# A change to a kernel

A Trainium2 kernel in raw Bass. Each change is traced through the code before it is run; then its result is given, and at the end why.

## The inputs

From the reference program:

~~~python
D_MODEL = 1024
BATCH = 1
SEQ = 512
DEPTH = 1
CTX_LEN = 256
GRID_W = 64
N_MOD = 6
POOL_WINDOWS = (2, 4, 8, 16)
N_POOL_GROUPS = len(POOL_WINDOWS)
POOL_GROUP_DIM = D_MODEL // 8
D_POOL = N_POOL_GROUPS * POOL_GROUP_DIM
HEAD_DIM = 64
N_HEADS = D_MODEL // HEAD_DIM
D_RWKV = N_HEADS * HEAD_DIM
N_DIR = 2
LORA_W = 64
LORA_A = 64
LORA_G = 128
SHORT_CONV = 3
D_CONV = 3 * D_RWKV + N_DIR * LORA_W + N_DIR * LORA_A + LORA_G
N_BRANCHES = 2
D_IN = D_POOL + D_CONV + N_BRANCHES * D_MODEL
GN_EPS = 64e-5
RMS_EPS = 1e-6
DECAY_OFFSET = 0.5
N_GROUPS = 4
EXPERTS_PER_GROUP = 8
N_EXPERTS = N_GROUPS * EXPERTS_PER_GROUP
TOP_K = 2
D_EXPERT = D_MODEL // 4
kernel_name = 'hybrid_pool_rwkv7_hmoe_dit'
_drawn_inputs = setup_inputs
def setup_inputs(seed: int = 0) -> dict:
    key = jax.random.key(seed)
    ks = iter(jax.random.split(key, 40))
    L = DEPTH
    def nrm(shape, scale):
        return jax.random.normal(next(ks), shape, jnp.float32) * scale
    conv_base = jnp.array([0.25, 0.5, 0.25], jnp.float32)[None, :, None]
    return {
        'x': nrm((BATCH, SEQ, D_MODEL), 1.0),
        'c': nrm((BATCH, D_MODEL), 1.0),
        'ctx': nrm((BATCH, CTX_LEN, D_MODEL), 1.0),
        'c_ctx': nrm((D_MODEL,), 1.0),
        'ada_w': nrm((L, D_MODEL, N_MOD * D_MODEL), 0.5 * D_MODEL ** -0.5),
        'ada_b': nrm((L, N_MOD * D_MODEL), 0.02),
        'norm_gains': 1.0 + nrm((L, 4, D_MODEL), 0.05),
        'w_in': nrm((L, D_MODEL, D_IN), D_MODEL ** -0.5),
        'conv_w': conv_base + nrm((L, SHORT_CONV, D_CONV), 0.05),
        'pool_w': nrm((L, N_POOL_GROUPS, POOL_GROUP_DIM, POOL_GROUP_DIM), POOL_GROUP_DIM ** -0.5),
        'pool_scale': 1.0 + nrm((L, D_POOL), 0.05),
        'pool_proj': nrm((L, D_POOL, D_MODEL), D_POOL ** -0.5),
        'w0': jax.random.uniform(next(ks), (L, N_DIR, D_RWKV), jnp.float32, -6.0, 0.0),
        'w2': nrm((L, N_DIR, LORA_W, D_RWKV), 0.1),
        'a0': nrm((L, N_DIR, D_RWKV), 0.5),
        'a2': nrm((L, N_DIR, LORA_A, D_RWKV), 0.1),
        'g2': nrm((L, LORA_G, D_RWKV), LORA_G ** -0.5),
        'k_k': 0.85 + nrm((L, D_RWKV), 0.05),
        'k_a': 1.0 + nrm((L, D_RWKV), 0.05),
        'r_k': nrm((L, N_HEADS, HEAD_DIM), 0.1),
        'lnx_w': 1.0 + nrm((L, D_RWKV), 0.05),
        'lnx_b': nrm((L, D_RWKV), 0.02),
        'rwkv_proj': nrm((L, D_RWKV, D_MODEL), D_RWKV ** -0.5),
        'w_out': nrm((L, D_MODEL, D_MODEL), D_MODEL ** -0.5),
        'router_group_w': nrm((L, D_MODEL, N_GROUPS), D_MODEL ** -0.5),
        'router_group_b': nrm((L, N_GROUPS), 0.01),
        'router_expert_w': nrm((L, D_MODEL, N_EXPERTS), D_MODEL ** -0.5),
        'router_expert_b': nrm((L, N_EXPERTS), 0.01),
        'expert_w_gate': nrm((L, N_EXPERTS, D_MODEL, D_EXPERT), D_MODEL ** -0.5),
        'expert_w_up': nrm((L, N_EXPERTS, D_MODEL, D_EXPERT), D_MODEL ** -0.5),
        'expert_w_down': nrm((L, N_EXPERTS, D_EXPERT, D_MODEL), D_EXPERT ** -0.5),
    }
def setup_inputs(seed=0):
    import zlib
    import numpy as np
    out = dict(_drawn_inputs(seed))
    spreads = {}
    factors = {'lnx_b': 3.52}
    for name, (base, spread) in spreads.items():
        noise = np.random.default_rng([zlib.crc32(name.encode()), seed]).standard_normal(out[name].shape)
        drawn = base * np.exp(spread * noise) if base else spread * noise
        out[name] = __import__('jax').numpy.asarray(drawn.astype(out[name].dtype))
    for name, factor in factors.items():
        out[name] = (out[name] * factor).astype(out[name].dtype)
    return out
~~~

## The kernel

This version passes the check below. Parts that the changes do not touch are left out, as marked.

~~~python
from contextlib import ExitStack
import concourse.bass as bass
import numpy as np
from concourse import mybir
F32 = mybir.dt.float32
U32 = mybir.dt.uint32
I32 = mybir.dt.int32
ALU = mybir.AluOpType
ACT = mybir.ActivationFunctionType
AX = mybir.AxisListType
ds = bass.ds
P = 128
D = 1024
KT = D // P
SEQ, CTX = 512, 256
TOK = CTX + SEQ
HD = 64
C = 64
CTX_CHUNKS, LAT_CHUNKS = CTX // C, SEQ // C
CHUNKS = CTX_CHUNKS + LAT_CHUNKS
# ... lines 21 to 28 left out
(P_CR, P_CK, P_CV, P_W0, P_A0, P_KK, P_KA, P_RK) = (0, 3, 6, 9, 11, 13, 14, 15)
# ... lines 30 to 35 left out
def mask_table():
    r, c = np.arange(P)[:, None], np.arange(P)[None, :]
    same = (r // HD) == (c // HD)
    t = {"ident": r == c, "heads": same, "before": r < c, "ones": r + c >= 0, "eye": r % HD == c % HD,
         "both": np.where(c < HD, r % HD < c % HD, r % HD <= c % HD),
         "both_back": np.where(c < HD, r % HD > c % HD, r % HD >= c % HD)}
    for b in (1, 2, 4, 8, 16):
        low = (r % HD // (2 * b) == c % HD // (2 * b)) & (r // b % 2 == 1) & (c // b % 2 == 0)
        t[f"level{b}"], t[f"level{b}_back"] = low, low.T
# ... lines 45 to 58 left out
def flat(ap, at, n):
    names = "abcdefg"[:len(ap.shape)]
    return ap.rearrange(f"{' '.join(names)} -> ({' '.join(names)})")[ds(at, n)]
class Order:
    def __init__(self, sem, names):
        self.sem, self.names = sem, names
        self.at = {n: k + 1 + len(names) for k, n in enumerate(names)}
        self.next = 0
    def start(self, engine):
        engine.sem_inc(self.sem, len(self.names))
    def done(self, name, ins):
        assert self.names[self.next % len(self.names)] == name, (name, self.names[self.next % len(self.names)])
        self.next += 1
        ins.then_inc(self.sem, 1)
    def value(self, name, i=0, back=0):
        return i * len(self.names) + (self.at[name] - back * len(self.names))
def begin(nc, g, I, lr_w, lr_loaded):
    NT, NF, H = TOK // P, 2 * D // 512, 32
    with ExitStack() as ctx:
        sb = lambda n, s, d=F32: ctx.enter_context(nc.sbuf_tensor(n, s, d))
        sem = lambda n: ctx.enter_context(nc.semaphore(n))
        xs, st = g["space"].rearrange("p (t n) -> p t n", n=D), sb("x_stat", [P, 4, NT])
        spare = g["bonus"][:, :, :].rearrange("p k t -> p (k t)")
        xn, sq = spare[:, 0:2 * D].rearrange("p (u n) -> p u n", u=2), spare[:, 2 * D:3 * D]
        rows = spare[:, 3 * D:4 * D].rearrange("p (q n) -> p q n", q=NF // 2)
        cvec, sig, both = sb("cvec", [P, 2, KT]), sb("csig", [P, 2, KT]), sb("csilu", [P, 2, KT])
# ... lines 85 to 94 left out
        with nc.Block() as block:
            @block.sync
            def _(sp):
                sp.dma_start(cvec[:, :, :], I["cvecs"]).then_inc(c_loaded, 16)
                for t in range(NT):
                    src = I["ctx"][t * P:t * P + P, :] if t < CTX // P else I["x"][(t - 2) * P:(t - 1) * P, :]
                    sp.dma_start(xs[:, t, :], src).then_inc(x_loaded[t], 16)
# ... lines 102 to 108 left out
            def _(act):
# ... lines 110 to 125 left out
                for k in range(KT):
                    part = hT[:, k, 0:CTX]
                    act.activation(part, part, ACT.Identity, scale=mod[:, KT + k, 1:2], bias=mod[:, k, 1:2])
            @block.vector
            def _(dve):
# ... lines 131 to 134 left out
                for h in range(2):
                    dve.tensor_copy(lhs[:, :, h * H:h * H + H], both[:, h, :].unsqueeze(2).to_broadcast([P, KT, H]))
# ... lines 137 to 154 left out
                gain = g["chan"][:, 0:KT].unsqueeze(2).to_broadcast([P, KT, 2])
# ... lines 156 to 158 left out
                for k in range(KT):
                    part = hT[:, k, CTX:TOK]
                    dve.tensor_scalar(part, part, mod[:, KT + k, 0:1], mod[:, k, 0:1], ALU.mult, ALU.add)
# ... lines 162 to 187 left out
def low_rank_inputs(nc, g, I, w, wl, first_loads):
    with ExitStack() as ctx:
        sb = lambda n, s, d=F32: ctx.enter_context(nc.sbuf_tensor(n, s, d))
        sem = lambda n: ctx.enter_context(nc.semaphore(n))
# ... lines 192 to 195 left out
        with nc.Block() as block:
# ... lines 197 to 200 left out
            def _(pe):
                pe.wait_ge(wl, 16)
                for j in range(3):
                    for part, (a, n) in enumerate(((CTX, SEQ), (0, CTX))):
                        if j == 2 and part == 1:
                            continue
                        for k in range(KT):
                            last = pe.matmul(ps[j][part][:, 0:n], w[:, j, k, :], hT[:, k, a:a + n], start=(k == 0), stop=(k == KT - 1))
                    last.then_inc(mm, 1)
            @block.vector
            def _(dve):
                for j in range(3):
                    dve.wait_ge(mm, j + 1)
                    tap = lambda q: chan[:, 16 + 3 * j + q:17 + 3 * j + q]
                    for part, (a, n) in enumerate(((CTX, SEQ), (0, CTX))):
                        if j == 2 and part == 1:
                            continue
                        s = ps[j][part]
                        dve.tensor_scalar(y[:, j, a:a + n], s[:, 0:n], tap(1), None, ALU.mult)
                        dve.drain()
                        dve.scalar_tensor_tensor(out=y[:, j, a + 1:a + n], in0=s[:, 0:n - 1], scalar=tap(0), in1=y[:, j, a + 1:a + n], op0=ALU.mult, op1=ALU.add)
                        dve.drain()
                        dve.scalar_tensor_tensor(out=y[:, j, a:a + n - 1], in0=s[:, 1:n], scalar=tap(2), in1=y[:, j, a:a + n - 1], op0=ALU.mult, op1=ALU.add)
# ... lines 224 to 227 left out
            def _(act):
# ... lines 229 to 231 left out
                act.activation(xg[:, :], y[:, 2, CTX:TOK], ACT.Sigmoid)
# ... lines 233 to 235 left out
def prepare(nc, g, I, w, par, wload):
    with ExitStack() as ctx:
        sb = lambda n, s, d=F32: ctx.enter_context(nc.sbuf_tensor(n, s, d))
        sem = lambda n: ctx.enter_context(nc.semaphore(n))
        rk = sb("pr_rk", [P, P])
        r, k, v = sb("pr_r", [P, TOK]), sb("pr_k", [P, TOK]), sb("pr_v", [P, TOK])
        kraw, ksq, kk = sb("pr_kraw", [P, TOK]), sb("pr_ksq", [P, TOK]), sb("pr_kk", [P, TOK])
        norm = sb("pr_norm", [P, TOK])
        s_dec, rates = sb("pr_s", [P, 2, TOK]), sb("pr_rate", [P, 2, 2, TOK])
        reset = sb("pr_reset", [P, 2, CHUNKS, C])
        cum = sb("pr_cum", [P, 2, TOK])
        e_ins, e_outs = (sb(f"pr_e{j}", [P, 2, TOK]) for j in range(2))
        kd, bb = sb("pr_kd", [P, 2, TOK]), sb("pr_bb", [P, TOK])
        LATE_K = 2 * TOK // 512
        k_ka, k_rest = g["space"][:, 0:TOK], g["space"][:, TOK:2 * TOK]
        rkd = sb("pr_rkd", [P, SEQ])
        KR = sb("pr_KR", [P, 2, CHUNKS, 2, C])
# ... lines 253 to 269 stand in the diff
        low_rank = {"a": (1, g["xa"], (PAIR[1], PAIR[0])), "w": (0, g["xw"], (PAIR[0], PAIR[1]))}
        mixed = {"k": (1, k, B_K, B_KC, P_CK), "r": (0, r, B_R, None, P_CR), "v": (2, v, B_V, B_VC, P_CV)}
        def body(u):
            return w[:, u, :].rearrange("p (j n) -> p j n", n=P), lambda q: par[:, u, q:q + 1]
        with nc.Block() as block:
            @block.sync
            def _(sp):
                sp.sem_inc(vstored, 16)
                for d in range(2):
                    sp.sem_inc(stored[d], 32)
                def store(m, mt):
# ... lines 281 to 310 stand in the diff
            @block.tensor
            def _(pe):
                pe_o.start(pe)
                with pe.Fori(0, KT // 2) as i:
                    for u in range(2):
                        wv, pr = body(u)
                        m = i * 2 + u
                        pe.wait_ge(wload[u], (i + 1) * 32)
                        def project(name):
# ... lines 320 to 325 stand in the diff
                            pe_o.done(name, last)
                        def low(name):
                            maps, src, pairs = low_rank[name]
                            for part, (a, n) in enumerate(parts):
                                for d in range(2):
                                    h = slice(HD * d, HD * d + HD)
# ... lines 332 to 359 stand in the diff
            @block.scalar
            def _(act):
                act_o.start(act)
                with act.Fori(0, KT // 2) as i:
                    for u in range(2):
                        wv, pr = body(u)
                        m = i * 2 + u
                        act.wait_ge(wload[u], (i + 1) * 32)
                        def tap(name, used):
                            _j, y, b, bc, q = mixed[name]
                            act.wait_ge(dve_s, dve_o.value(used, m, 1))
                            if name == "v":
                                act.wait_ge(vstored, (m + 1) * 16)
                            act.wait_ge(pe_s, pe_o.value(name, m))
                            last = act.activation(y[:, lat], b[:, :], ACT.Copy, scale=pr(q + 1))
                            if bc is not None:
                                last = act.activation(y[:, 0:CTX], bc[:, 0:CTX], ACT.Copy, scale=pr(q + 1))
                            act_o.done(f"tap_{name}", last)
                        def sig(name):
                            d = int(name[1])
                            pair = low_rank[name[0]][2][d]
                            y, p0 = (rate, P_A0 + d) if name[0] == "a" else (s_dec, P_W0 + d)
                            act.wait_ge(pe_s, pe_o.value(name, m))
                            for part, (a, n) in enumerate(parts):
                                last = act.activation(y[:, d, a:a + n], pair[part][:, 0:n], ACT.Sigmoid, bias=pr(p0))
                            act_o.done(f"sig_{name}", last)
                        rate = rates[:, u, :, :]
# ... lines 387 to 407 stand in the diff
            @block.gpsimd
            def _(pool):
                pool_o.start(pool)
                with pool.Fori(0, KT // 2) as i:
                    for u in range(2):
                        m = i * 2 + u
                        rate = rates[:, u, :, :]
                        pool.wait_ge(dve_s, dve_o.value("kraw", m))
                        for d in range(2):
                            pool.wait_ge(act_s, act_o.value(f"sig_a{d}", m))
                            pool.tensor_tensor(kd[:, d, :], rate[:, d, :], k_ka[:, :], ALU.mult)
                            pool.drain()
                            pool_o.done(f"kd{d}", pool.tensor_tensor(kd[:, d, :], kd[:, d, :], k_rest[:, :], ALU.add))
            @block.vector
            def _(dve):
                dve_o.start(dve)
                dve.memset(reset[:, :, :, :], 1.0)
                dve.memset(KR[:, :, 0:CTX_CHUNKS, 1, :], 0.0)
                dve.drain()
                dve.memset(reset[:, 0, :, 0:1], 0.0)
                dve.memset(reset[:, 1, :, C - 1:C], 0.0)
                dve.drain()
                dve.memset(g["small"][:, 0:1], GN_EPS)
                dve.memset(g["small"][:, 1:2], RMS_EPS)
                dve.tensor_scalar(g["mean_w"], g["mask"]("heads"), 1.0 / HD, None, ALU.mult)
                with dve.Fori(0, KT // 2) as i:
                    for u in range(2):
                        wv, pr = body(u)
                        m = i * 2 + u
                        mreg = dve.snap(i * 2 + u)
# ... lines 438 to 450 stand in the diff
                                for s, a, n in todo:
                                    dst = y[:, a + 1:a + n] if tap == 0 else y[:, a:a + n - 1]
                                    src = s[:, 0:n - 1] if tap == 0 else s[:, 1:n]
                                    last = dve.scalar_tensor_tensor(out=dst, in0=src, scalar=pr(q + tap), in1=dst, op0=ALU.mult, op1=ALU.add)
# ... lines 455 to 478 stand in the diff
                            chunks = lambda x: x.rearrange("p (c t) -> p c t", t=C)
                            e_in, e_out = e_ins[:, d, :], e_outs[:, d, :]
                            later, sooner, end = ((slice(1, C), slice(0, C - 1), slice(0, 1)), (slice(0, C - 1), slice(1, C), slice(C - 1, C)))[d]
                            dve.drain()
                            dve.scalar_tensor_tensor(out=bb[:, :], in0=kk[:, :], scalar=-1.0, in1=rate[:, d, :], op0=ALU.mult, op1=ALU.mult)
                            dve.wait_ge(act_s, act_o.value(f"exp{d}", m))
                            dve.wait_ge(stored[d], (m + 1) * 32)
                            dve.tensor_tensor(KR[:, d, :, 0, later], chunks(kk[:, :])[:, :, later], chunks(e_in[:, :])[:, :, sooner], ALU.mult)
                            dve.tensor_copy(KR[:, d, :, 0, end], chunks(kk[:, :])[:, :, end])
                            dve.tensor_tensor(KR[:, d, CTX_CHUNKS:, 1, :], chunks(r[:, lat]), chunks(e_in[:, lat]), ALU.mult)
                            dve.tensor_copy(g["decay_end"][:, d, :, ds(mreg, 1)], chunks(e_in[:, :])[:, :, (C - 1) * (1 - d):(C - 1) * (1 - d) + 1])
# ... lines 490 to 495 stand in the diff
        k, n = i - 1, i + 1
        two = lambda s, j: [(s, j, 0), (s, j, 1)]
        front = lambda s: two(s, i) if 0 <= i < CHUNKS else []
        back = lambda s: two(s, k) if k >= 0 and (s != "Y" or k >= CTX_CHUNKS) and (s != "S" or k < CHUNKS - 1) else []
        ahead = lambda s: two(s, n) if n < CHUNKS else []
        rows_of = lambda *parts: [("Z", n, part) for part in parts] if n < CHUNKS else []
        out += front("G2") + front("Tr1") + front("Vt") + back("P")[0:1] + front("X2") + back("P")[1:2]
        out += front("G4") + front("Tr2") + back("XTr") + front("X4") + back("U")
        out += front("G8") + front("Tr4") + back("Y") + front("X8") + back("S") + rows_of(0, 1)
        out += front("G16") + front("Tr8") + rows_of(2) + front("X16") + rows_of(3)
        out += front("G32") + front("Tr16") + ahead("BKt") + front("X32")
    return out
def recurrence(nc, g):
# ... lines 509 to 511 left out
    unit_at = {x: n for n, x in enumerate(UNITS)}
    pe_at = {x: n + 1 for n, x in enumerate(UNITS)}
# ... lines 514 to 527 left out
    act_at = {x: n + 1 for n, x in enumerate(by_act)}
    dve_at = {x: n + 1 for n, x in enumerate(by_dve)}
# ... lines 530 to 535 left out
    with ExitStack() as ctx:
        sem = lambda nm: ctx.enter_context(nc.semaphore(nm))
        sb = lambda nm, s: ctx.enter_context(nc.sbuf_tensor(f"rc_{nm}", [P, 2] + s, F32))
        two = lambda nm, s: [sb(f"{nm}{u}", s) for u in range(2)]
        KR, Z, UV, BKt = two("KR", [KT, 2, C]), two("Z", [2, KT, 2 * C]), two("UV", [KT, 2, C]), two("BKt", [KT, 2, C])
        yc = [ctx.enter_context(nc.sbuf_tensor(f"rc_yc{u}", [P, Q, 2, C], F32)) for u in range(2)]
        BK, V, S = sb("BK", [KT, 2, C]), sb("V", [KT, C]), sb("S", [KT, C])
# ... lines 543 to 545 left out
        bank = ctx.enter_context(nc.psum_tensor("rc_ps", [P, 4, 2, 512], F32))
        kr_loaded, bk_loaded, v_loaded = [sem("rc_kr0"), sem("rc_kr1")], sem("rc_bk"), sem("rc_v")
        pe_s, act_s, dve_s, eye_s, clear_s, masked_s = sem("rc_pe"), sem("rc_act"), sem("rc_dve"), sem("rc_eye"), sem("rc_clear"), sem("rc_masked")
        state_s = sem("rc_state")
        y_stored = [sem("rc_y_stored0"), sem("rc_y_stored1")]
        eyes = g["mask"]("eye")[:, 0:C].unsqueeze(1).to_broadcast([P, 2 * KT, C])
# ... lines 552 to 555 left out
        def slot(stage, i, d):
            return bank[:, unit_at[(stage, i, d)] % 4, :, :]
        with nc.Block() as block:
            @block.sync
            def _(sp):
                NY = P * KT * C
                def load_pairs(dst, src, i, sem_):
                    for d in range(2):
                        sp.dma_start(dst[:, d, :, :, :].rearrange("p i b t -> p (i b t)"),
                                     src[d, chunk_of(d, i)].rearrange("p i n -> p (i n)")).then_inc(sem_, 16)
# ... lines 566 to 568 left out
                def store(i):
                    sp.wait_ge(dve_s, dve_at[("Y", i, 0)])
                    at = (chunk_of(0, i) - CTX_CHUNKS) * NY
                    sp.dma_start(g["y_chunks"][0:1, at:at + NY].rearrange("a (p n) -> (a p) n", p=P),
                                 yc[i % 2][:, :, :, :].rearrange("p q s t -> p (q s t)")).then_inc(y_stored[i % 2], 16)
                load_pairs(BK, g["bk_dram"], 0, bk_loaded)
                load_pairs(KR[0], g["kr_dram"], 0, kr_loaded[0])
                load_v(0)
                load_pairs(KR[1], g["kr_dram"], 1, kr_loaded[1])
                for i in range(1, CHUNKS + 1):
                    if i < CHUNKS:
                        sp.wait_ge(pe_s, pe_at[("BKt", i - 1, 1)])
                        load_pairs(BK, g["bk_dram"], i, bk_loaded)
                        sp.wait_ge(pe_s, pe_at[("Vt", i - 1, 1)])
                        load_v(i)
                    if i >= 2 and i < CHUNKS:
                        sp.wait_ge(pe_s, pe_at[("P", i - 2, 1)])
                        load_pairs(KR[i % 2], g["kr_dram"], i, kr_loaded[i % 2])
                    if i - 2 >= CTX_CHUNKS:
                        store(i - 2)
                store(CHUNKS - 1)
# ... lines 590 to 592 left out
            def _(pe):
                def wait_read(stage, i, d):
                    name = ("P out" if i >= CTX_CHUNKS else "P state") if stage == "P" else stage
                    if (name, i, d) in act_at:
                        pe.wait_ge(act_s, act_at[(name, i, d)])
                    if (stage, i, d) in dve_at:
                        pe.wait_ge(dve_s, dve_at[(stage, i, d)])
                def begin(stage, i, d):
# ... lines 601 to 603 left out
                    elif n == 3:
                        pe.wait_ge(g["u_read"], 1)
                    return slot(stage, i, d)
                def operands(i, part):
                    d, u = part // 2, i % 2
                    w = 2 * C if i >= CTX_CHUNKS else C
                    out = begin("Z", i, part)
                    for j in range(Q):
                        p = part % 2 * Q + j
                        for b in range(2):
                            at = OWN[b]
                            last = pe.matmul(out[:, b, j * P:j * P + w], BK[at, d, p, :, :].rearrange("p j t -> p (j t)"),
                                             KR[u][at, d, p, :, :].rearrange("p j t -> p (j t)")[:, 0:w], start=True, stop=True)
                    last.then_inc(pe_s, 1)
                def turn(stage, i, d, src, n=Q):
                    out = begin(stage, i, d)
                    for q in range(n):
                        last = pe.transpose(out[:, q // Q, q % Q * P:q % Q * P + P], src(q), g["ident"])
                    last.then_inc(pe_s, 1)
                def state_products(i, d):
# ... lines 624 to 626 left out
                    for q in range(Q):
                        for s in range(2):
                            p = pair_of(q, s)
                            for b in range(2):
                                pe.matmul(to(q, s, b), S[OWN[b], d, p, :], KR[u][OWN[b], d, p, :, :].rearrange("p j t -> p (j t)")[:, 0:w], start=(q % 2 + s == 0), stop=False)
# ... lines 632 to 636 left out
                    last.then_inc(pe_s, 1)
                def across(stage, i, d, lhs, rhs, there):
# ... lines 639 to 644 left out
                    last.then_inc(pe_s, 1)
                def inverse_product(b, i, d):
                    u = i % 2
                    pe.wait_ge(dve_s, dve_at[("T1" if b == 2 else f"X{b // 2}", i, d)])
# ... lines 649 to 651 left out
                def inverse_update(b, i, d):
                    pe.wait_ge(act_s, act_at[(f"Tr{b // 2}", i, d)])
# ... lines 654 to 659 left out
                def state(k, d):
                    if d == 0:
                        pe.wait_ge(clear_s, k + 1)
                    if k:
                        pe.wait_ge(dve_s, dve_at[("S", k - 1, d)])
                    else:
                        pe.wait_ge(state_s, 1)
                    pe.wait_ge(act_s, act_at[("Vt", k, d)])
                    pe.wait_ge(masked_s, 2 * k + d + 1)
                    state_products(k, d)
                def turn_state(k, d):
                    pe.wait_ge(act_s, act_at[("P state", k, d)])
                    turn("XTr", k, d, lambda q: XT[:, d, q, :, :].rearrange("p s t -> p (s t)"))
                def solved(k, d):
                    pe.wait_ge(act_s, act_at[("XTr", k, d)])
                    pe.wait_ge(dve_s, dve_at[("X32", k, d)])
# ... lines 676 to 680 left out
                    last.then_inc(pe_s, 1)
                def output(k, d):
                    v = k % 2
                    pe.wait_ge(act_s, act_at[("U", k, d)])
                    pe.wait_ge(dve_s, dve_at[("U", k, d)])
                    across("Y", k, d, lambda at, q, s, h: UV[v][at, d, pair_of(q, s), h, :], lambda at, q, s, h: Z[v][at, d, h, pair_of(q, s), C:P], True)
                def state_update(k, d):
                    v = k % 2
                    pe.wait_ge(act_s, act_at[("U", k, d)])
                    pe.wait_ge(dve_s, dve_at[("U", k, d)])
                    pe.wait_ge(act_s, act_at[("BKt", k, d)])
# ... lines 692 to 695 left out
                    last.then_inc(pe_s, 1)
# ... lines 697 to 699 left out
                def turn_bk(n, d):
                    pe.wait_ge(bk_loaded, (n + 1) * 32)
                    turn("BKt", n, d, lambda p: BK[:, d, p, :, :].rearrange("p j t -> p (j t)"), KT)
                def rows_of(n, part):
                    pe.wait_ge(bk_loaded, (n + 1) * 32)
                    pe.wait_ge(kr_loaded[n % 2], (n // 2 + 1) * 32)
                    operands(n, part)
                t = SEQ // P - 1
                for k in range(KT):
                    last = pe.matmul(bank[:, 3, 0, :], g["hT"][:, k, CTX + t * P:CTX + t * P + P], g["w_pool"][:, k, :], start=(k == 0), stop=(k == KT - 1))
# ... lines 710 to 749 left out
            def _(act):
                act.wait_ge(g["u_made"], SEQ // P)
                act.activation(g["u"][:, SEQ // P - 1, :], bank[:, 3, 0, :], ACT.Copy).then_inc(g["u_read"], 1)
                for s, i, d in UNITS:
                    u = i % 2
                    src = slot(s, i, d)
                    turned = src[:, 0, :].rearrange("p (q b t) -> p q b t", q=Q, b=2)
                    if (s, i, d) in act_at or s == "P":
                        act.wait_ge(pe_s, pe_at[(s, i, d)])
                    if s == "Z":
                        w, at = 2 * C if i >= CTX_CHUNKS else C, d % 2 * Q
                        act.activation(Z[u][:, d // 2, :, at:at + Q, 0:w], src.rearrange("p b (j n) -> p b j n", n=P)[:, :, :, 0:w], ACT.Copy).then_inc(act_s, 1)
                    elif s == "Vt":
                        act.activation(UV[u][0:HD, d, 0::2, :, :], turned[0:HD], ACT.Copy).then_inc(act_s, 1)
                        act.activation(UV[u][HD:P, d, 1::2, :, :], turned[HD:P], ACT.Copy).then_inc(act_s, 1)
                    elif s == "BKt":
                        act.activation(BKt[u][:, d, :, :, :].rearrange("p i b t -> p (i b t)"), src.rearrange("p k n -> p (k n)"), ACT.Copy).then_inc(act_s, 1)
                    elif s == "P":
                        both = src.rearrange("p k (j n) -> p (k j) n", n=P)
                        act.activation(XT[:, d, :, :, :].rearrange("p q s t -> p (q s) t"), both[:, :, 0:C], ACT.Copy).then_inc(act_s, 1)
                        if i >= CTX_CHUNKS:
                            if i - 2 >= CTX_CHUNKS and d == 0:
                                act.wait_ge(y_stored[u], (i - CTX_CHUNKS) // 2 * 16)
                            act.activation(y_place(i, d).rearrange("p q s t -> p (q s) t"), both[:, :, C:P], ACT.Copy).then_inc(act_s, 1)
                    elif s == "XTr":
                        act.activation(X[:, d, :, :, :], turned, ACT.Copy).then_inc(act_s, 1)
                    elif s == "U":
                        act.activation(UV[u][0:HD, d, 1::2, :, :], turned[0:HD], ACT.Copy).then_inc(act_s, 1)
                    elif s[0] == "G":
                        act.activation(G[:, d, :, :, :], src[:, :, 0:Q * C].rearrange("p s (q t) -> p s q t", q=Q), ACT.Copy).then_inc(act_s, 1)
                    elif s[0:2] == "Tr":
                        act.activation(Tt[:, d, :, :, :], turned, ACT.Copy).then_inc(act_s, 1)
            @block.gpsimd
            def _(pool):
                for i in range(CHUNKS):
                    u = i % 2
                    if i >= 2:
                        pool.wait_ge(pe_s, pe_at[("Tr16", i - 2, 1)])
                        pool.wait_ge(dve_s, dve_at[("turned", i - 2, 1)])
# ... lines 789 to 791 left out
                    if i >= 2:
                        pool.wait_ge(pe_s, pe_at[("S", i - 2, 1)])
# ... lines 794 to 796 left out
                    for d in range(2):
                        both = g["masks"][:, MASKS.index("both") + d, :]
                        pool.wait_ge(act_s, act_at[("Z", i, 2 * d + 1)])
# ... lines 800 to 808 left out
            def _(dve):
# ... lines 810 to 813 left out
                for s, i, d in by_dve:
                    u = i % 2
                    if s not in ("T1", "turned"):
                        dve.wait_ge(pe_s, pe_at[(s, i, d)])
                        src = slot(s, i, d)
                        by_side = src[:, :, 0:Q * C].rearrange("p k (q t) -> p k q t", q=Q)
                    if s == "T1":
                        dve.wait_ge(act_s, act_at[("Z", i, 2 * d + 1)])
                        if i >= 2 and d == 0:
                            dve.wait_ge(pe_s, pe_at[("XTr", i - 2, 1)])
# ... lines 824 to 828 left out
                        dve.copy_predicated(T[u][:, d, :, :, :].rearrange("p q b t -> p b q t"), level(1, d), XT[:, d, :, :, :].rearrange("p (b r) c t -> p b (r c) t", b=2)).then_inc(dve_s, 1)
                    elif s == "turned":
                        dve.drain()
                        dve.transpose(Tf[:, d, :, :, :].rearrange("p q b t -> p (q b t)"), T[u][:, d, :, :, :].rearrange("p q b t -> p (q b t)")).then_inc(dve_s, 1)
                    elif s == "X32":
                        dve.drain()
                        dve.copy_predicated(Tf[:, d, :, :, :].rearrange("p q b t -> p b q t"), level("32t", d), by_side).then_inc(dve_s, 1)
                    elif s[0] == "X":
                        dve.copy_predicated(T[u][:, d, :, :, :].rearrange("p q b t -> p b q t"), level(int(s[1:]), d), by_side).then_inc(dve_s, 1)
                    elif s == "U":
                        turned = src[:, 0, :].rearrange("p (q b t) -> p q b t", q=Q, b=2)
                        dve.tensor_copy(UV[u][HD:P, d, 0::2, :, :], turned[HD:P]).then_inc(dve_s, 1)
                    elif s == "Y":
                        dve.wait_ge(act_s, act_at[("P out", i, d)])
                        out = y_place(i, d).rearrange("p q s t -> p s q t")
                        dve.tensor_tensor(out, out, by_side, ALU.add).then_inc(dve_s, 1)
                    else:
# ... lines 846 to 849 left out
                        dve.tensor_tensor(state, state, ends, ALU.mult).then_inc(dve_s, 1)
def pool_buffers(nc, ctx):
    sb = lambda n, s: ctx.enter_context(nc.sbuf_tensor(n, s, F32))
    space = sb("pl_w_box", [P, KT * D])
    return {"space": space, "pw": sb("pl_pw", [P, 4, P]), "box": space[:, :].rearrange("p (j t n) -> p j t n", j=4, n=SEQ),
            "w_out": space[:, :].rearrange("p (k n) -> p k n", k=KT), "pw_loaded": ctx.enter_context(nc.semaphore("pl_pw_loaded")),
            "boxed": [ctx.enter_context(nc.semaphore(f"pl_box{j}")) for j in range(4)]}
def read_out(nc, g, I, ry, py, merged, pb, later, next_loads):
    with ExitStack() as ctx:
        sb = lambda n, s, d=F32: ctx.enter_context(nc.sbuf_tensor(n, s, d))
        sem = lambda n: ctx.enter_context(nc.semaphore(n))
# ... lines 861 to 877 left out
        with nc.Block() as block:
# ... lines 879 to 928 left out
            def _(act):
                def read_pool(n):
# ... lines 931 to 934 left out
                    else:
                        act.activation(py[:, j, :], pooled[:, :], ACT.Copy, scale=chan[:, 41 + j:42 + j]).then_inc(pool_read, 1)
                read_pool(0)
                for j in range(N + 2):
# ... lines 939 to 943 left out
                    if j >= 2:
                        t = j - 2
                        if t % 2 == 1:
# ... lines 947 to 953 left out
                            act.activation(two, two, ACT.Exp, scale=-0.5).then_inc(rs_s, 2)
# ... lines 955 to 976 left out
                            dve.tensor_tensor(out, out, g["bonus"][:, k, :], ALU.add)
# ... lines 978 to 981 left out
def merge_buffers(nc, ctx):
    return ctx.enter_context(nc.sbuf_tensor("mg_w", [P, 2, MG, P], F32)), [ctx.enter_context(nc.semaphore(f"mg_loaded{u}")) for u in range(2)]
def merge(nc, g, I, py, ry, merged, w, loaded, next_loads):
    NR, HK = 4 * D // 512, KT // 2
    with ExitStack() as ctx:
        sb = lambda n, s, d=F32: ctx.enter_context(nc.sbuf_tensor(n, s, d))
        sem = lambda n: ctx.enter_context(nc.semaphore(n))
# ... lines 989 to 997 left out
        with nc.Block() as block:
# ... lines 999 to 1021 left out
            def _(pe):
                def rest(n, bank):
                    pe.wait_ge(half_read, 2 * n + 2)
                    pe.matmul(bank[0:32, :], g["mask"]("ones")[:, 0:32], acc[:, n % 2, :], start=True, stop=True).then_inc(row_s, 1)
# ... lines 1026 to 1056 left out
            def _(dve):
                def add_bias(n, bank):
                    dve.wait_ge(row_s, n + 1)
                    dve.wait_ge(bias_loaded[n % 2], (n // 2 + 1) * 16)
                    dve.tensor_tensor(brow[:, n % 2, :], brow[:, n % 2, :], bank[0:1, :], ALU.add).then_inc(rested, 1)
# ... lines 1062 to 1085 left out
def project_out(nc, g, I, merged, x1, logits, w, w_loaded, ew, wl):
    NT = SEQ // P
    with ExitStack() as ctx:
        sb = lambda n, s, d=F32: ctx.enter_context(nc.sbuf_tensor(n, s, d))
        sem = lambda n: ctx.enter_context(nc.semaphore(n))
# ... lines 1091 to 1208 left out
EXPERT_W = KT * 2 * FE + 2 * D
def gather_tokens(pool, g, rows, list_):
    return pool.indirect_dma_start(out=rows, out_offset=None, in_=g["f_dram"], in_offset=bass.IndirectOffsetOnAxis(ap=list_, axis=0))
def route(nc, g, I, logits, R, ew, wl, xe):
    NT, NR = SEQ // P, NE - FIXED
    with ExitStack() as ctx:
        sb = lambda n, s, d=F32: ctx.enter_context(nc.sbuf_tensor(n, s, d))
        sem = lambda n: ctx.enter_context(nc.semaphore(n))
# ... lines 1217 to 1225 left out
        chosen, both, pos, tmp, prod = span(0, 2).rearrange("p (j n) -> p j n", j=2), by_token(span(2)), by_token(span(3)), by_token(span(4)), by_group(span(5))
        ma, mb, e2, w1 = (sb(f"rt_m{j}", [P, NT, 1]) for j in "abcd")
# ... lines 1228 to 1246 left out
        with nc.Block() as block:
# ... lines 1248 to 1270 left out
            def _(act):
                act.wait_ge(ex, 1)
                act.activation(eg[:, :, :], tg[:, :, :], ACT.Exp).then_inc(ex_done, 1)
                act.wait_ge(ex, 2)
                act.activation(e2[:, :, :], mb[:, :, :], ACT.Exp).then_inc(ex_done, 1)
# ... lines 1276 to 1391 left out
def load_expert(sp, I, place, sem_, at):
    up, dn = place
    n = KT * 2 * FE
    src = flat(I["w_experts"], at, P * EXPERT_W).rearrange("(p n) -> p n", p=P)
    sp.dma_start(up, src[:, 0:n]).then_inc(sem_, 16)
    sp.dma_start(dn, src[:, n:EXPERT_W]).then_inc(sem_, 16)
def experts(nc, g, I, R, ew, wl, xe, small, out):
    NT = SEQ // P
    with ExitStack() as ctx:
        sb = lambda n, s, d=F32: ctx.enter_context(nc.sbuf_tensor(n, s, d))
        sem = lambda n: ctx.enter_context(nc.semaphore(n))
# ... lines 1403 to 1446 left out
        def store(eng, rows, at, sem_):
            eng.dma_start(flat(g["y_dram"], at, NYE).rearrange("(p n) -> p n", p=P), rows).then_inc(sem_, 16)
# ... lines 1449 to 1461 left out
        loaded, gathered, stored = sem("sp_w"), sem("sp_gathered"), sem("sp_stored")
# ... lines 1463 to 1469 left out
        with nc.Block() as block:
            @block.sync
            def _(sp):
# ... lines 1473 to 1488 left out
                def body(i):
# ... lines 1490 to 1497 left out
                    sp.wait_ge(stored, i * 16 + 16)
# ... lines 1499 to 1506 left out
            def _(pool):
# ... lines 1508 to 1519 left out
                def body(i):
# ... lines 1521 to 1524 left out
                    pool.tensor_copy(idx[:, 0, :], R["tok"][:, ds(tile, 1)]).then_inc(o["idx"], 1)
# ... lines 1526 to 1596 left out
            def _(act):
# ... lines 1598 to 1630 left out
                def scale(t):
                    act.wait_ge(gath[t], 32)
                    act.activation(got[t][0], got[t][0], ACT.Copy, scale=R["gate"][:, 0, t:t + 1]).then_inc(scaled_s, 1)
                def root(t):
# ... lines 1635 to 1637 left out
                    act.activation(st[:, t, 1:2], st[:, t, 0:1], ACT.Sqrt, scale=1.0 / D, bias=g["small"][:, 1:2]).then_inc(root_s, 1)
# ... lines 1639 to 1676 left out
def layout(a):
    a = {k: np.asarray(v) for k, v in a.items()}
    L = {k: (v[0] if k not in ("x", "ctx", "c", "c_ctx") else v) for k, v in a.items()}
# ... lines 1680 to 1686 left out
    conv = L["conv_w"]
# ... lines 1688 to 1720 left out
def program(nc, I, out):
    with ExitStack() as ctx:
# ... lines 1723 to 1743 left out
        g["bonus"] = sb("bonus_sb", [P, KT, SEQ])
# ... lines 1745 to 1753 left out
        with ExitStack() as inner:
# ... lines 1755 to 1761 left out
            with ExitStack() as low:
                lr_w, lr_loaded = low.enter_context(nc.sbuf_tensor("lr_w", [P, 3, KT, P], F32)), low.enter_context(nc.semaphore("lr_loaded"))
# ... lines 1764 to 1768 left out
        with ExitStack() as mixers:
# ... lines 1770 to 1796 left out
            g["gathered"] = [mixers.enter_context(nc.semaphore(f"ex_gathered{v}")) for v in range(2)]
# ... lines 1798 to 1810 left out
~~~

## The check

Each version is built for the chip and then run in the instruction-level simulator with its race detector on. The run must end, and the outputs must be finite and agree with the reference within bounds. A version can fail by a data race, a semaphore race, a deadlock, NaN or inf, wrong values, a read of memory that it has not written, or a refusal by the build. The simulator fills memory that was never written with NaN and refuses most reads of bytes that still belong to an earlier tile.

## Change 1, to the kernel above

~~~diff
--- before.py
+++ after.py
@@ -253,17 +253,19 @@
         BK = sb("pr_BK", [P, 2, CHUNKS, 2, C])
         one_less = sb("pr_1ka", [P, 1])
         bank = [ctx.enter_context(nc.psum_tensor(f"pr_ps{j}", [P, 512], F32)) for j in range(8)]
-        B_R, B_K, B_V, B_KC, B_VC = bank[0:5]
-        PAIR = [(bank[5], bank[6]), (B_R, bank[7])]
+        B_R, B_K, B_V = bank[0:3]
+        B_KC, B_VC = bank[3][:, 0:CTX], bank[3][:, CTX:2 * CTX]
+        PAIR = [(bank[5], bank[6]), (bank[4], bank[7])]
+        NORM = (B_K, B_KC)
         B_BONUS = bank[7]
-        INPUT = (B_K, B_KC, B_V)
+        INPUT = (B_K, B_R, B_V)
         pe_s, act_s, dve_s, pool_s = sem("pr_pe"), sem("pr_act"), sem("pr_dve"), sem("pr_pool")
         stored = [sem("pr_st0"), sem("pr_st1")]
         vstored = sem("pr_vst")
         hT, heads = g["hT"], g["mask"]("heads")
-        pe_o = Order(pe_s, ["k", "a0", "a1", "r", "v", "w0", "w1", "norm", "bonus"])
-        act_o = Order(act_s, ["tap_k", "sig_a0", "sig_a1", "tap_r", "ksq", "tap_v", "sig_w0", "sig_w1", "exp0", "rnorm", "exp1"])
-        dve_o = Order(dve_s, ["conv_k", "kraw", "conv_r", "kds", "conv_v", "cum0", "cum1", "guard", "bonus", "kk", "dec0", "dec1"])
+        pe_o = Order(pe_s, ["k", "a0", "a1", "r", "norm", "w0", "w1", "v", "bonus"])
+        act_o = Order(act_s, ["tap_k", "sig_a0", "sig_a1", "ksq", "tap_r", "sig_w0", "sig_w1", "rnorm", "exp0", "exp1", "tap_v"])
+        dve_o = Order(dve_s, ["conv_k", "kraw", "conv_r", "guard", "cum0", "cum1", "kds", "kk", "dec0", "conv_v", "bonus", "dec1"])
         pool_o = Order(pool_s, ["kd0", "kd1"])
         lat = slice(CTX, TOK)
         parts = ((CTX, SEQ), (0, CTX))
@@ -281,30 +283,31 @@
                     sp.wait_ge(dve_s, dve_o.value("conv_v", m))
                     sp.dma_start(g["v_dram"].rearrange("c p m t -> p c (m t)")[:, :, ds(mt, C)],
                                  v[:, :].rearrange("p (c t) -> p c t", t=C)).then_inc(vstored, 16)
-                def store_operands(m, mt2):
-                    for d in range(2):
-                        sp.wait_ge(dve_s, dve_o.value(f"dec{d}", m))
-                        for dst, src in ((g["kr_dram"], KR), (g["bk_dram"], BK)):
-                            sp.dma_start(dst[d].rearrange("c p m n -> p c (m n)")[:, :, ds(mt2, 2 * C)],
-                                         src[:, d, :, :, :].rearrange("p c b t -> p c (b t)")).then_inc(stored[d], 16)
+                def store_operands(m, mt2, d):
+                    sp.wait_ge(dve_s, dve_o.value(f"dec{d}", m))
+                    for dst, src in ((g["kr_dram"], KR), (g["bk_dram"], BK)):
+                        sp.dma_start(dst[d].rearrange("c p m n -> p c (m n)")[:, :, ds(mt2, 2 * C)],
+                                     src[:, d, :, :, :].rearrange("p c b t -> p c (b t)")).then_inc(stored[d], 16)
                 with sp.Fori(0, KT // 2 - 1) as i:
                     for u in range(2):
                         m = i * 2 + u
                         mt, mt2 = sp.snap(i * 2 * C + u * C), sp.snap(i * 4 * C + u * 2 * C)
                         nxt_w = sp.snap(i * 2 * P * PREPW + (u + 2) * P * PREPW)
                         nxt_p = sp.snap(i * 2 * P * NPAR + (u + 2) * P * NPAR)
+                        store_operands(m, mt2, 0)
                         store(m, mt)
                         sp.wait_ge(pe_s, pe_o.value("bonus", m))
                         sp.dma_start(w[:, u, :], flat(I["w_prep"], nxt_w, P * PREPW).rearrange("(p n) -> p n", p=P)).then_inc(wload[u], 16)
                         sp.dma_start(par[:, u, :], flat(I["p_prep"], nxt_p, P * NPAR).rearrange("(p n) -> p n", p=P)).then_inc(wload[u], 16)
-                        store_operands(m, mt2)
+                        store_operands(m, mt2, 1)
                 sp.dma_start(g["w_pool"][:, LATE_K:, :], I["w_pool"][:, LATE_K:, :]).then_inc(g["wp_loaded"], 16)
                 for m in (KT - 2, KT - 1):
-                    store(m, m * C)
                     if m == KT - 1:
                         sp.wait_ge(pool_s, pool_o.value("kd1", m))
                         sp.dma_start(g["w_pool"][:, 0:LATE_K, :], I["w_pool"][:, 0:LATE_K, :]).then_inc(g["wp_loaded"], 16)
-                    store_operands(m, m * 2 * C)
+                    store_operands(m, m * 2 * C, 0)
+                    store(m, m * C)
+                    store_operands(m, m * 2 * C, 1)
                 for d in range(2):
                     sp.wait_ge(stored[d], (KT + 1) * 32)
                 sp.wait_ge(vstored, (KT + 1) * 16)
@@ -320,6 +323,10 @@
                             j, _y, lat_bank, ctx_bank, _q = mixed[name]
                             for kt in range(KT):
                                 last = pe.matmul(lat_bank[:, :], wv[:, j * KT + kt, :], hT[:, kt, lat], start=(kt == 0), stop=(kt == KT - 1))
+                            if name == "k":
+                                pe.wait_ge(dve_s, dve_o.value("conv_v", m, 1))
+                            elif name == "v":
+                                pe.wait_ge(dve_s, dve_o.value("guard", m))
                             if ctx_bank is not None:
                                 for kt in range(KT):
                                     last = pe.matmul(ctx_bank[:, 0:CTX], wv[:, j * KT + kt, :], hT[:, kt, 0:CTX], start=(kt == 0), stop=(kt == KT - 1))
@@ -332,28 +339,25 @@
                                     last = pe.matmul(pairs[d][part][:, 0:n], wv[h, 3 * KT + maps, :], src[h, a:a + n], start=True, stop=True)
                                     if part == 1:
                                         pe_o.done(f"{name}{d}", last)
-                        pe.wait_ge(dve_s, dve_o.value("conv_k", m, 1))
+                        pe.wait_ge(dve_s, dve_o.value("guard", m, 1))
                         project("k")
                         pe.wait_ge(dve_s, dve_o.value("bonus", m, 1))
                         pe.wait_ge(act_s, act_o.value("sig_w1", m, 1))
                         low("a")
-                        pe.wait_ge(act_s, act_o.value("sig_a0", m))
                         project("r")
-                        pe.wait_ge(dve_s, dve_o.value("conv_v", m, 1))
+                        pe.wait_ge(act_s, act_o.value("ksq", m))
+                        for part, (a, n) in enumerate(parts):
+                            last = pe.matmul(NORM[part][:, 0:n], heads, ksq[:, a:a + n], start=True, stop=True)
+                        pe_o.done("norm", last)
+                        low("w")
                         project("v")
-                        pe.wait_ge(act_s, act_o.value("sig_a1", m))
-                        pe.wait_ge(dve_s, dve_o.value("conv_r", m))
-                        low("w")
-                        pe.wait_ge(act_s, act_o.value("sig_w0", m))
-                        for part, (a, n) in enumerate(parts):
-                            last = pe.matmul(PAIR[0][part][:, 0:n], heads, ksq[:, a:a + n], start=True, stop=True)
-                        pe_o.done("norm", last)
                         pe.wait_ge(act_s, act_o.value("sig_w1", m))
                         pe.wait_ge(dve_s, dve_o.value("kds", m))
                         pe_o.done("bonus", pe.matmul(B_BONUS[:, :], rk[:, :], rkd[:, :], start=True, stop=True))
-                pe.wait_ge(dve_s, dve_o.value("conv_v", KT - 1))
                 pe.wait_ge(g["wp_loaded"], 32)
                 for t in range(3):
+                    if t == 2:
+                        pe.wait_ge(dve_s, dve_o.value("conv_v", KT - 1))
                     for j, k in enumerate([*range(LATE_K, KT), *range(LATE_K)]):
                         last = pe.matmul(INPUT[t][:, :], hT[:, k, CTX + t * P:CTX + t * P + P], g["w_pool"][:, k, :], start=(j == 0), stop=(j == KT - 1))
                     last.then_inc(g["u_made"], 1)
@@ -387,21 +391,20 @@
                         tap("k", "kraw")
                         sig("a0")
                         sig("a1")
-                        tap("r", "dec1")
                         act.wait_ge(dve_s, dve_o.value("kraw", m))
                         act_o.done("ksq", act.activation(ksq[:, :], kraw[:, :], ACT.Square))
-                        tap("v", "bonus")
+                        tap("r", "dec1")
                         sig("w0")
                         sig("w1")
+                        act.wait_ge(dve_s, dve_o.value("guard", m))
+                        act.activation(norm[:, :], norm[:, :], ACT.Ln)
+                        act.drain()
+                        act_o.done("rnorm", act.activation(norm[:, :], norm[:, :], ACT.Exp, scale=-0.5))
                         for d in range(2):
                             act.wait_ge(dve_s, dve_o.value(f"cum{d}", m))
                             act.activation(e_ins[:, d, :], cum[:, d, :], ACT.Exp, scale=-DECAY)
                             act_o.done(f"exp{d}", act.activation(e_outs[:, d, :], cum[:, d, :], ACT.Exp, scale=DECAY))
-                            if d == 0:
-                                act.wait_ge(dve_s, dve_o.value("guard", m))
-                                act.activation(norm[:, :], norm[:, :], ACT.Ln)
-                                act.drain()
-                                act_o.done("rnorm", act.activation(norm[:, :], norm[:, :], ACT.Exp, scale=-0.5))
+                        tap("v", "bonus")
                 for t in range(3):
                     act.wait_ge(g["u_made"], t + 1)
                     act.activation(g["u"][:, t, :], INPUT[t][:, :], ACT.Copy)
@@ -438,13 +441,8 @@
                         rate = rates[:, u, :, :]
                         dve.wait_ge(wload[u], (i + 1) * 32)
                         dve.tensor_scalar(one_less[:, :], pr(P_KA), -1.0, 1.0, ALU.mult, ALU.add)
-                        for name in ("k", "r", "v"):
+                        def conv(name):
                             _j, y, b, bc, q = mixed[name]
-                            if name == "v":
-                                dve.wait_ge(pool_s, pool_o.value("kd1", m))
-                                dve.tensor_tensor(rkd[:, :], kd[:, 0, lat], kd[:, 1, lat], ALU.add)
-                                dve.drain()
-                                dve_o.done("kds", dve.tensor_tensor(rkd[:, :], rkd[:, :], r[:, lat], ALU.mult))
                             dve.wait_ge(act_s, act_o.value(f"tap_{name}", m))
                             todo = [(b, CTX, SEQ)] + ([(bc, 0, CTX)] if bc is not None else [])
                             for tap in (0, 2):
@@ -455,24 +453,26 @@
                                 if tap == 0:
                                     dve.drain()
                             dve_o.done(f"conv_{name}", last)
-                            if name == "k":
-                                dve.drain()
-                                dve.tensor_scalar(k_ka[:, :], k[:, :], pr(P_KA), None, ALU.mult)
-                                dve.tensor_scalar(k_rest[:, :], k[:, :], one_less[:, 0:1], None, ALU.mult)
-                                dve.tensor_scalar(rk[:, :], heads, pr(P_RK), None, ALU.mult)
-                                dve_o.done("kraw", dve.tensor_scalar(kraw[:, :], k[:, :], pr(P_KK), None, ALU.mult))
+                        conv("k")
+                        dve.drain()
+                        dve.tensor_scalar(k_ka[:, :], k[:, :], pr(P_KA), None, ALU.mult)
+                        dve.tensor_scalar(k_rest[:, :], k[:, :], one_less[:, 0:1], None, ALU.mult)
+                        dve.tensor_scalar(rk[:, :], heads, pr(P_RK), None, ALU.mult)
+                        dve_o.done("kraw", dve.tensor_scalar(kraw[:, :], k[:, :], pr(P_KK), None, ALU.mult))
+                        conv("r")
+                        dve.wait_ge(pe_s, pe_o.value("norm", m))
+                        for part, (a, n) in enumerate(parts):
+                            last = dve.tensor_scalar(norm[:, a:a + n], NORM[part][:, 0:n], 1e-24, None, ALU.max)
+                        dve_o.done("guard", last)
                         for d in range(2):
                             f = slice(None, None, 1 if d == 0 else -1)
                             rs = reset[:, d, :, :].rearrange("p c t -> p (c t)")
                             dve.wait_ge(act_s, act_o.value(f"sig_w{d}", m))
                             dve_o.done(f"cum{d}", dve.tensor_tensor_scan(cum[:, d, f], rs[:, f], s_dec[:, d, f], 0.0, ALU.mult, ALU.add))
+                        dve.wait_ge(pool_s, pool_o.value("kd1", m))
+                        dve.tensor_tensor(rkd[:, :], kd[:, 0, lat], kd[:, 1, lat], ALU.add)
                         dve.drain()
-                        dve.wait_ge(pe_s, pe_o.value("norm", m))
-                        for part, (a, n) in enumerate(parts):
-                            last = dve.tensor_scalar(norm[:, a:a + n], PAIR[0][part][:, 0:n], 1e-24, None, ALU.max)
-                        dve_o.done("guard", last)
-                        dve.wait_ge(pe_s, pe_o.value("bonus", m))
-                        dve_o.done("bonus", dve.tensor_tensor(g["bonus"][:, ds(mreg, 1), :], B_BONUS[:, :].unsqueeze(1), v[:, lat].unsqueeze(1), ALU.mult))
+                        dve_o.done("kds", dve.tensor_tensor(rkd[:, :], rkd[:, :], r[:, lat], ALU.mult))
                         dve.wait_ge(act_s, act_o.value("rnorm", m))
                         dve_o.done("kk", dve.tensor_tensor(kk[:, :], kraw[:, :], norm[:, :], ALU.mult))
                         for d in range(2):
@@ -490,6 +490,11 @@
                             dve.drain()
                             dve.tensor_tensor(BK[:, d, :, 1 - u, :], chunks(bb[:, :]), chunks(e_out[:, :]), ALU.mult)
                             dve_o.done(f"dec{d}", dve.tensor_tensor(BK[:, d, :, u, :], chunks(kd[:, d, :]), chunks(e_out[:, :]), ALU.mult))
+                            if d == 0:
+                                conv("v")
+                                dve.drain()
+                                dve.wait_ge(pe_s, pe_o.value("bonus", m))
+                                dve_o.done("bonus", dve.tensor_tensor(g["bonus"][:, ds(mreg, 1), :], B_BONUS[:, :].unsqueeze(1), v[:, lat].unsqueeze(1), ALU.mult))
 def recurrence_units():
     out = []
     for i in range(-1, CHUNKS + 1):
~~~

### Trace

1. Hunks in order.
 - Banks: B_R=0, B_K=1, B_V=2, bank 3 split into B_KC columns 0:256 and B_VC 256:512. PAIR[0]=(5,6), PAIR[1]=(4,7), NORM=(1, 3 low half), B_BONUS=7, INPUT=(1,0,2). The name lists of `pe_o`, `act_o`, `dve_o` are permuted; their lengths stay 9, 11, 12.
 - SP: `store_operands` is split per direction, d=0 before `store`.
 - PE: new waits in `project`; norm moves after r, v after w; tail waits change.
 - ACT: ksq before tap_r, rnorm before exp0, tap_v last.
 - DVE: `conv` function; guard after conv_r; kds after cum1; conv_v and bonus after dec0.

2. Does `Order.done` assert at build?
 - PE code gives k, a0, a1, r, norm, w0, w1, v, bonus.
 - ACT gives tap_k, sig_a0, sig_a1, ksq, tap_r, sig_w0, sig_w1, rnorm, exp0, exp1, tap_v.
 - DVE gives conv_k, kraw, conv_r, guard, cum0, cum1, kds, kk, dec0, conv_v, bonus, dec1.
 All three match their lists. For m=0, `value(name, 0, 1)` is index+1, at most the length that `start` adds, so the back-waits pass at once.

3. Bank 3 is now shared by columns. The Trainium skill, under PSUM, says a first matmul clears the bits of the whole 2 KiB bank, and that engines collide by bank and quadrant rather than by address. So both halves need the same ordering. Writers for one m are k ctx, norm ctx, v ctx.
 - k ctx at m: `pe.wait_ge(dve_s, dve_o.value("conv_v", m, 1))` comes before it. conv_v(m-1) waited for tap_v(m-1), so both readers of the high half are done, and guard(m-1) is earlier on DVE. For m=0 the value is 10, under the initial 12.
 - norm ctx: PE waits ksq(m), which follows ACT's wait for kraw(m); conv_k and tap_k are earlier. No reader of bank 3 is left.
 - v ctx: `pe.wait_ge(dve_s, dve_o.value("guard", m))`, so the DVE read of the norm in the low half is done before bits clear.
 No accumulation group is open while another starts, since PE issues each group whole. Could ACT tap_k(m) read bank 3 while DVE conv_v(m-1) does? tap_k waits pe k(m), whose ctx part waited for conv_v(m-1); ordered.

4. Bank 1 (B_K): k lat at m waits guard(m-1), the last reader of the norm. Norm lat waits ksq(m), after conv_k. Bank 0 (B_R): readers tap_r and conv_r of m-1 precede guard(m-1), awaited at the top of the trip. Bank 2: project("v") lat has no wait directly ahead of it for conv_v(m-1), but the k ctx wait of the same trip has already passed it.

5. Banks 4 to 7.
 - low("a") sends a0 to (4,7) and a1 to (5,6), after bonus(m-1) and sig_w1(m-1). These cover the bonus read of bank 7 and both w reads.
 - low("w") sends w0 to (5,6) and w1 to (4,7). The removed waits on sig_a0 and sig_a1 are the suspicion; ksq stands after sig_a1 in ACT's order, and PE waited for ksq(m). The old wait on conv_r guarded bank 0 as PAIR[1][0], now bank 4, so it is not needed.
 - bonus to bank 7 waits sig_w1(m). Different row tiles never meet in one bank without such a wait.

6. Same-engine reads on DVE. The Trainium skill, on VectorE, says the automatic pipeline flush does not make a same-engine read-after-write safe.
 - k: explicit `dve.drain()` after conv("k").
 - r: conv_r ends undrained, but its reader, the second rkd multiply, follows the kds drain; KR reads come later.
 - The drain directly after the scans was dropped; cum is read only by ACT through cum{d}, norm by ACT through guard and by DVE's kk after its rnorm wait.
 - kraw into kk: conv_r's internal drain lies between. kk into bb: drain at the head of the d body.
 - v into bonus: drain after conv("v"). bb at d=1 overwrites bytes that the d=0 product read, with conv_v's drain between.

7. Buffers across trips, ACT side.
 - ksq(m) overwrites what norm(m-1) read: tap_k(m) waited pe k(m), which is later than norm(m-1) on PE.
 - k: tap_k waits kraw(m-1). r: tap_r waits dec1(m-1), after the last KR read; this also covers s_dec, e_ins and e_outs before sig_w and exp.
 - norm: guard(m) writes after DVE itself waited rnorm(m-1).
 - cum(m): DVE waited exp1(m-1) in dec1(m-1).
 - v: tap_v(m) waits bonus(m-1) and vstored (m+1)*16; store m-1 brings it to 16+16m, equal.
 - rates[u]: the last reader is dec1(m-2), before kraw(m-1), awaited by tap_k(m).

8. Pool and PE inputs. kd is rewritten after kraw(m), which follows dec1(m-1). k_ka is rewritten after kd1(m-1), which DVE awaited for kds. rk and rkd: DVE waited pe bonus(m-1) at its own bonus step, before rewriting either.

9. SP reload of `w[:, u]` and `par[:, u]`. It follows store(m)'s conv_v wait and pe bonus(m). bonus is the last PE op of the trip. The last par uses are ACT tap_v and DVE conv_v, both covered; printed bonus and dec1 lines use no `pr`. Each stored[d] grows by 32 per trip, and DVE waits (m+1)*32 before KR[:, d], so the next pair is issued only after the earlier one has landed. Last: 32+8*32 = (KT+1)*32, as waited.

10. Is there a cycle? For one m: pe k, tap_k, conv_k, kraw, ksq, norm, guard, pe v; in parallel pe r, tap_r, conv_r, then sig_w, cum, rnorm, exp0, exp1, tap_v. DVE's dec0 needs exp0 and stored[0]; conv_v needs tap_v, and ACT reaches it without any dec of the same m. tap_r needs dec1(m-1), which needs only exp1(m-1) and an earlier store. PE bonus needs kds, which needs kd1 and precedes conv_v. PE k(m+1) ctx waits conv_v(m), whose inputs PE has issued. SP waits dec0, conv_v, bonus, dec1 in a producible order. No cycle.

11. Tail. t=0 writes bank 1, after guard(7), awaited in v. t=1 writes bank 0, after conv_r(7), earlier than guard(7). t=2 writes bank 2 behind `conv_v` of KT-1. SP loads `w_pool[:, 0:LATE_K]` over k_ka and k_rest after kd1(7), their last read; PE waits wp_loaded 32. ACT's copies read INPUT[t] after u_made, DVE having left those banks.

12. Operands: B_KC and B_VC are slices indexed again with `0:CTX`, `0:n - 1`, `1:n`, n=256, in range. PSUM outputs are F32 and each DVE instruction takes one PSUM input. The arithmetic is unchanged.

13. Every suspicion closed. The riskiest new access is v ctx in bank 3 beside the norm, closed by the guard(m) wait, with its mirror closed by conv_v(m-1). Forecast: the version passes.

Verdict before the run: it passes the check (chance of passing: 92 in 100).

### Result

The version passed the check. It also gave the right result on a Trainium2 chip.

## Why change 1 passed

A near version failed with a data race:

~~~text
PsumBankConflict: PSUM bank conflict (core 0): PE WRITE(pr_ps3) and the earlier DVE READ(pr_ps3) both use PSUM bank 3, partitions 0-31, and nothing orders them: the earlier instruction is DVE instruction #66 and engine PE is only synchronized with DVE instructions through #62.
Prior Instruction I-1004 : DVE TensorScalarPtr out=[dt.float32@pr_norm_set:[[768, 128], [1, 256]]] in=[dt.float32@pr_ps3_set:[[512, 128], [1, 256]], 0.000000000000000000000001] op0=AluOpType.max reverse0=False op1=AluOpType.bypass reverse1=False apply_transpose=False is_tensor_scalar_addr=False is_scalar_tensor_tensor=False is_tensor_tensor_scan=False negate_second_output=False  update:S[pr_dve]++1
[cut]
~~~

From that version to this one:

~~~diff
--- before.py
+++ after.py
@@ -326,4 +326,6 @@
                             if name == "k":
                                 pe.wait_ge(dve_s, dve_o.value("conv_v", m, 1))
+                            elif name == "v":
+                                pe.wait_ge(dve_s, dve_o.value("guard", m))
                             if ctx_bank is not None:
                                 for kt in range(KT):
~~~

The easiest place to break is PSUM bank 3. `B_KC, B_VC = bank[3][:, 0:CTX], bank[3][:, CTX:2 * CTX]` puts the context columns of k and v in one bank, and `NORM = (B_K, B_KC)` adds the context part of the norm. The column halves are disjoint, but that does not help. The Trainium skill's PSUM page keeps engines apart by bank and quadrant, and the message applies the same rule.

PE writes v's columns there while DVE may still be reading the norm for `guard`. PE's earlier wait on `ksq` reaches DVE only up to `kraw`. The line that orders the pair is `pe.wait_ge(dve_s, dve_o.value("guard", m))` before v's context matmuls.

The near version differs only by that branch. Its message names a PE write of `pr_ps3` and the earlier DVE #66. The printed `op0=AluOpType.max` from `pr_ps3` into `pr_norm` identifies #66 as the context half of `guard`. PE was synchronized only through #62, likely `kraw`. The PE instruction is not printed; it is likely v's first context matmul.

In the other direction, `dve_o.value("conv_v", m, 1)` holds k's context matmuls until the previous v reads are done. The norm matmuls follow `ksq`, hence `conv_k`. The version without the `conv_v` wait is not run.

The trace in hindsight. Step 3 decided it: it found the shared bank, gave the bank rule and named the `guard` wait that the near version lacks.

Step 10 is false in "dec1(m-1), which needs only exp1(m-1) and an earlier store". On DVE, dec1 also stands behind `conv("v")` and the bonus product, so it needs tap_v(m-1) and PE's bonus(m-1) too. Neither needs tap_r(m), so no cycle arises.

Step 11 rests on left-out lines where it places `w_pool[:, 0:LATE_K]` over `k_ka` and `k_rest`, since the definition of `g["w_pool"]` is not printed.

The pass settles the deadlock doubt for this build. The near version's message confirms that `ksq` alone does not cover the guard reads.

To carry over. When a change packs two PSUM results into one bank by columns, list every reader and writer of the whole bank, and for each PE write find the wait that covers the last read by another engine of any column, the neighbour's half included.
